# Attention and memory turn-arounds moved to the SP DMA queue, and the differential-attention head norm redone with block transposes

A Trainium2 kernel in Tile, reviewed for correctness before it was run.

## The reference

~~~python
import math
import jax, jax.numpy as jnp
from jax import lax
import numpy as np
D_MODEL = 1024
BATCH = 1
SEQ = 512
DEPTH = 1
CHUNK = 64
Q_BLOCK = 128
MEM_LEN = 256
HEAD_DIM = 64
BR_W = 512
N_BRANCH = 4
A_HEADS = BR_W // (2 * HEAD_DIM)
F_HEADS = BR_W // HEAD_DIM
CONV_W = BR_W
CONV_K = 31
SC_W = BR_W
SC_K = 3
IN_COLS = 3 * BR_W + (3 * BR_W + F_HEADS) + 2 * CONV_W + 3 * SC_W
X_HEADS = 4
X_HEAD_DIM = 128
X_W = X_HEADS * X_HEAD_DIM
D_FF = 2816
FFN_K = 3
EPS = 1e-6
kernel_name = "hybrid_parallel_gated_streaming_encoder"
def _rms_norm(x, g):
    xf = x.astype(jnp.float32)
    y = xf * lax.rsqrt(jnp.mean(xf * xf, axis=-1, keepdims=True) + EPS)
    return (y * g.astype(jnp.float32)).astype(x.dtype)
def _layer_norm(x, g, b):
    xf = x.astype(jnp.float32)
    mu = jnp.mean(xf, axis=-1, keepdims=True)
    var = jnp.mean(jnp.square(xf - mu), axis=-1, keepdims=True)
    y = (xf - mu) * lax.rsqrt(var + EPS)
    return (y * g.astype(jnp.float32) + b.astype(jnp.float32)).astype(x.dtype)
def _dwconv_causal(x, w):
    K, C = w.shape
    return lax.conv_general_dilated(x, w[:, None, :].astype(x.dtype), window_strides=(1,),
                                    padding=[(K - 1, 0)], dimension_numbers=('NWC', 'WIO', 'NWC'),
                                    feature_group_count=C)
def _diff_attention(q, k, v, lam, t_pos):
    B, S, H = q.shape[:3]
    nb = S // Q_BLOCK
    scale = HEAD_DIM ** -0.5
    qb = q.reshape(B, nb, Q_BLOCK, H, 2, HEAD_DIM).transpose(1, 0, 2, 3, 4, 5)
    tq = t_pos.reshape(nb, Q_BLOCK)
    k_chunk = t_pos // CHUNK
    def one(args):
        q_blk, tq_blk = args
        s = jnp.einsum('bqhcd,bkhcd->bhcqk', q_blk, k, preferred_element_type=jnp.float32) * scale
        mask = k_chunk[None, :] <= (tq_blk // CHUNK)[:, None]
        p = jax.nn.softmax(jnp.where(mask, s, -jnp.inf), axis=-1)
        a = p[:, :, 0] - lam * p[:, :, 1]
        return jnp.einsum('bhqk,bkhe->bqhe', a.astype(v.dtype), v)
    o = lax.map(one, (qb, tq))
    return o.transpose(1, 0, 2, 3, 4).reshape(B, S, H, 2 * HEAD_DIM)
def _forgetting_attention(q, k, v, log_f, t_pos):
    B, S, H = q.shape[:3]
    nb = S // Q_BLOCK
    scale = HEAD_DIM ** -0.5
    c = jnp.cumsum(log_f.astype(jnp.float32), axis=1)
    c_k = c.transpose(0, 2, 1)
    qb = q.reshape(B, nb, Q_BLOCK, H, HEAD_DIM).transpose(1, 0, 2, 3, 4)
    cb = c.reshape(B, nb, Q_BLOCK, H).transpose(1, 0, 3, 2)
    tq = t_pos.reshape(nb, Q_BLOCK)
    def one(args):
        q_blk, c_blk, tq_blk = args
        s = jnp.einsum('bqhd,bkhd->bhqk', q_blk, k, preferred_element_type=jnp.float32) * scale
        s = s + c_blk[..., None] - c_k[:, :, None, :]
        mask = t_pos[None, :] <= tq_blk[:, None]
        p = jax.nn.softmax(jnp.where(mask, s, -jnp.inf), axis=-1)
        return jnp.einsum('bhqk,bkhd->bqhd', p.astype(v.dtype), v)
    o = lax.map(one, (qb, cb, tq))
    return o.transpose(1, 0, 2, 3, 4).reshape(B, S, H * HEAD_DIM)
def setup_inputs(seed: int = 0) -> dict:
    key = jax.random.key(seed)
    ks = iter(jax.random.split(key, 48))
    L, D = DEPTH, D_MODEL
    def nrm(shape, scale):
        return jax.random.normal(next(ks), shape, jnp.float32) * scale
    def gain(shape):
        return 1.0 + nrm(shape, 0.05)
    return {
        "x": nrm((BATCH, SEQ, D), 1.0),
        "mem": nrm((BATCH, MEM_LEN, D), 1.0),
        "norm_mix_pre": gain((L, D)),
        "norm_mix_post": gain((L, D)),
        "w_in": nrm((L, D, IN_COLS), D ** -0.5),
        "b_fgt": 2.0 + nrm((L, F_HEADS), 0.1),
        "lam_q1": nrm((L, HEAD_DIM), 0.1),
        "lam_k1": nrm((L, HEAD_DIM), 0.1),
        "lam_q2": nrm((L, HEAD_DIM), 0.1),
        "lam_k2": nrm((L, HEAD_DIM), 0.1),
        "diff_norm": gain((L, 2 * HEAD_DIM)),
        "b_glu": nrm((L, 2 * CONV_W), 0.02),
        "conv_dw": nrm((L, CONV_K, CONV_W), CONV_K ** -0.5),
        "conv_dw_b": nrm((L, CONV_W), 0.02),
        "conv_ln_g": gain((L, CONV_W)),
        "conv_ln_b": nrm((L, CONV_W), 0.02),
        "sc_w": nrm((L, SC_K, SC_W), SC_K ** -0.5),
        "w_branch": nrm((L, N_BRANCH, BR_W, D), BR_W ** -0.5),
        "w_gate": nrm((L, D, N_BRANCH * D), D ** -0.5),
        "b_gate": nrm((L, N_BRANCH * D), 0.02),
        "w_out": nrm((L, D, D), D ** -0.5),
        "norm_x_pre": gain((L, D)),
        "norm_x_post": gain((L, D)),
        "norm_mem": gain((L, D)),
        "w_xq": nrm((L, D, X_W), D ** -0.5),
        "w_xkv": nrm((L, D, 2 * X_W), D ** -0.5),
        "w_xo": nrm((L, X_W, D), X_W ** -0.5),
        "norm_ffn_pre": gain((L, D)),
        "norm_ffn_post": gain((L, D)),
        "w_up": nrm((L, D, 2 * D_FF), D ** -0.5),
        "ffn_dw": nrm((L, FFN_K, 2 * D_FF), FFN_K ** -0.5),
        "ffn_dw_b": nrm((L, 2 * D_FF), 0.02),
        "w_down": nrm((L, D_FF, D), D_FF ** -0.5),
    }
def reference(x, mem, norm_mix_pre, norm_mix_post, w_in, b_fgt, lam_q1, lam_k1, lam_q2, lam_k2,
              diff_norm, b_glu, conv_dw, conv_dw_b, conv_ln_g, conv_ln_b, sc_w, w_branch, w_gate,
              b_gate, w_out, norm_x_pre, norm_x_post, norm_mem, w_xq, w_xkv, w_xo, norm_ffn_pre,
              norm_ffn_post, w_up, ffn_dw, ffn_dw_b, w_down):
    B, S, D = x.shape
    t_pos = jnp.arange(S, dtype=jnp.int32)
    sizes = [BR_W, BR_W, BR_W, BR_W, BR_W, BR_W, F_HEADS, 2 * CONV_W, SC_W, SC_W, SC_W]
    cuts = [int(v) for v in np.cumsum(sizes)[:-1]]
    for l in range(DEPTH):
        h = _rms_norm(x, norm_mix_pre[l])
        (a_q, a_k, a_v, f_q, f_k, f_v, f_g, c_u, s_x, s_b, s_c) = jnp.split(h @ w_in[l], cuts, axis=-1)
        lambda_init = 0.8 - 0.6 * math.exp(-0.3 * l)
        lam = (jnp.exp(jnp.sum(lam_q1[l].astype(jnp.float32) * lam_k1[l].astype(jnp.float32)))
               - jnp.exp(jnp.sum(lam_q2[l].astype(jnp.float32) * lam_k2[l].astype(jnp.float32))) + lambda_init)
        ya = _diff_attention(a_q.reshape(B, S, A_HEADS, 2, HEAD_DIM), a_k.reshape(B, S, A_HEADS, 2, HEAD_DIM),
                             a_v.reshape(B, S, A_HEADS, 2 * HEAD_DIM), lam, t_pos)
        ya = (_rms_norm(ya, diff_norm[l]) * (1.0 - lambda_init)).reshape(B, S, BR_W)
        log_f = jax.nn.log_sigmoid(f_g.astype(jnp.float32) + b_fgt[l].astype(jnp.float32))
        yf = _forgetting_attention(f_q.reshape(B, S, F_HEADS, HEAD_DIM), f_k.reshape(B, S, F_HEADS, HEAD_DIM),
                                   f_v.reshape(B, S, F_HEADS, HEAD_DIM), log_f, t_pos)
        c_a, c_g = jnp.split(c_u + b_glu[l], 2, axis=-1)
        yc = _dwconv_causal(c_a * jax.nn.sigmoid(c_g), conv_dw[l]) + conv_dw_b[l]
        yc = jax.nn.silu(_layer_norm(yc, conv_ln_g[l], conv_ln_b[l]))
        ys = s_b * _dwconv_causal(s_c * s_x, sc_w[l])
        br = jnp.stack([ya, yf, yc, ys], axis=2)
        proj = jnp.einsum('bsnc,ncd->bsnd', br, w_branch[l])
        gates = jax.nn.sigmoid(h @ w_gate[l] + b_gate[l]).reshape(B, S, N_BRANCH, D)
        mixed = jnp.sum(gates * proj, axis=2) @ w_out[l]
        x = x + _rms_norm(mixed, norm_mix_post[l])
        hx = _rms_norm(x, norm_x_pre[l])
        m = _rms_norm(mem, norm_mem[l])
        xq = (hx @ w_xq[l]).reshape(B, S, X_HEADS, X_HEAD_DIM)
        xk, xv = jnp.split(m @ w_xkv[l], 2, axis=-1)
        xk = xk.reshape(B, MEM_LEN, X_HEADS, X_HEAD_DIM)
        xv = xv.reshape(B, MEM_LEN, X_HEADS, X_HEAD_DIM)
        sx = jnp.einsum('bqhd,bkhd->bhqk', xq, xk, preferred_element_type=jnp.float32) * (X_HEAD_DIM ** -0.5)
        px = jax.nn.softmax(sx, axis=-1).astype(xv.dtype)
        ox = jnp.einsum('bhqk,bkhd->bqhd', px, xv).reshape(B, S, X_W) @ w_xo[l]
        x = x + _rms_norm(ox, norm_x_post[l])
        hf = _rms_norm(x, norm_ffn_pre[l])
        u = _dwconv_causal(hf @ w_up[l], ffn_dw[l]) + ffn_dw_b[l]
        u_g, u_v = jnp.split(u, 2, axis=-1)
        yff = (jax.nn.silu(u_g) * u_v) @ w_down[l]
        x = x + _rms_norm(yff, norm_ffn_post[l])
    return x
_drawn_inputs = setup_inputs
def setup_inputs(seed=0):
    import zlib
    import numpy as np
    out = dict(_drawn_inputs(seed))
    spreads = {}
    factors = {'b_fgt': 40.664,
     'lam_q1': 200.0,
     'lam_k2': 200.0,
     'b_glu': 7.569,
     'conv_dw_b': 4.499,
     'conv_ln_g': 2.99,
     'conv_ln_b': 8.0,
     'b_gate': 8.0,
     'ffn_dw_b': 4.171,
     'diff_norm': 3.879,
     'lam_k1': 8.0}
    for name, (base, spread) in spreads.items():
        noise = np.random.default_rng([zlib.crc32(name.encode()), seed]).standard_normal(out[name].shape)
        drawn = base * np.exp(spread * noise) if base else spread * noise
        out[name] = __import__('jax').numpy.asarray(drawn.astype(out[name].dtype))
    for name, factor in factors.items():
        out[name] = (out[name] * factor).astype(out[name].dtype)
    return out
~~~

## The kernel before

This version passed the check below.

Parts that the change does not touch are left out, as marked.

~~~python
import math
from collections import deque
from contextlib import ExitStack
from types import SimpleNamespace
import concourse.bass as bass
import concourse.tile as tile
from concourse import mybir
from concourse._compat import with_exitstack
F32 = mybir.dt.float32
F32R = mybir.dt.float32r
AF = mybir.ActivationFunctionType
ALU = mybir.AluOpType
AX = mybir.AxisListType
PSUM = bass.MemoryType.PSUM
DRAM = bass.MemoryType.DRAM
P = 128
S = 512
D = 1024
NT = S // P
NK = D // P
BR = 512
HD = 64
MEM = 256
DFF = 2816
NF = DFF // P
EPS = 1e-6
WB = 2 * 520
LINE = 256
HALF_SHIFT = 16
BIG = -float(2.0 ** 100)
LAMBDA_INIT = 0.8 - 0.6 * math.exp(-0.3 * 0)
O_AQ, O_AK, O_AV, O_FQ, O_FK, O_FV, O_FG = 0, 512, 1024, 1536, 2048, 2560, 3072
O_CA, O_CG, O_SX, O_SB, O_SC = 3080, 3592, 4104, 4616, 5128
# ... lines 34 to 58 left out
def hybrid_layer(ctx: ExitStack, tc: tile.TileContext, a: dict, out: bass.AP):
    nc = tc.nc
    V, A, G, PE, SP = nc.vector, nc.scalar, nc.gpsimd, nc.tensor, nc.sync
    gp = ctx.enter_context(tc.tile_pool(name="g", bufs=1))
    psum = ctx.enter_context(tc.tile_pool(name="ps", bufs=4, space=PSUM))
    dram = ctx.enter_context(tc.tile_pool(name="dr", bufs=1, space=DRAM))
    turn_of = SimpleNamespace(n=0, shared=True)
    def bank(tag=None):
# ... lines 67 to 69 left out
        return psum.tile([P, 512], F32, tag=tag, name=f"ps_{tag}", bufs=2)
# ... lines 71 to 76 left out
    ident = gp.tile([P, P], F32, name="ident")
# ... lines 78 to 80 left out
    nhalf = gp.tile([P, 8], F32, name="nhalf")
# ... lines 82 to 84 left out
    small = {n: gp.tile([P, k], F32, name=n) for n, k in (("lam", 1), ("bfg", 8), ("s_dn", 1))}
    ht_tiles = [gp.tile([P, NK, S], F32R, tag=n, name=n) for n in ("hth", "htl")]
    w_tiles, w_used = {}, {"wh": 0, "wl": 0}
    def space(pool, name, n):
        if n:
            pool.tile([P, n // 4], F32, name=name)
    for i in range(8):
        n = ("wh", "wl")[i % 2]
        w_tiles[n, i // 2] = gp.tile([P, WB], F32R, tag=f"{n}{i // 2}", name=n)
        if i == 0:
            small.update((n, gp.tile([P, k], F32, name=n)) for n, k in (("s_b_gate", 32), ("s_b_glu", 8), ("s_ln_g", 4)))
        elif i < 6:
            n = ("fz_raw", "fz", "fe", "fu", "fd")[i - 1]
            small[n] = gp.tile([P, NT * 8], F32, name=n)
# ... lines 99 to 101 left out
    small.update((n, gp.tile([P, k], F32, name=n)) for n, k in (("cq", NT * 8), ("s_ln_b", 4)))
    space(gp, "gap7", 160)
    def weights_tile(kind):
        i = w_used[kind]
        w_used[kind] += 1
        return w_tiles.pop((kind, i), None) or gp.tile([P, WB], F32R, tag=f"{kind}{i % 4}", name=kind)
    def split(ps, hi, lo, scale=None):
        if scale is None:
            A.copy(hi, ps)
# ... lines 111 to 116 left out
    def load_raw(src, shape, order=same, more=False):
# ... lines 118 to 124 left out
        else:
            raw = gp.tile([P, WB], F32, tag="wr", name="wr", bufs=2)
# ... lines 127 to 198 left out
    def rstd_of(pool, parts, n=1):
        m = pool.tile([P, n], F32, tag="st_m", name="st_m", bufs=4)
        r = pool.tile([P, n], F32, tag="st_r", name="st_r", bufs=4)
# ... lines 202 to 206 left out
    def normed(pool, x_t, gain, y_t, ends=None):
        ms = pool.tile([P, 1], F32, tag="st_s", name="st_s", bufs=4)
# ... lines 209 to 215 left out
        return y_t
    def to_channels(y_t, act, t):
        sl = slice(t * P, (t + 1) * P)
        for half in range(2):
# ... lines 220 to 224 left out
    def new_ht():
        if ht_tiles:
            return ht_tiles.pop(0), ht_tiles.pop(0)
        return (gp.tile([P, NK, S], F32R, tag="hth", name="hth"),
                gp.tile([P, NK, S], F32R, tag="htl", name="htl"))
    ht = new_ht()
    tc.swap_default_side()
    m1 = tc.tile_pool(name="m1", bufs=1)
    m1p = m1.__enter__()
    tc.swap_default_side()
    m2 = tc.tile_pool(name="m2", bufs=1)
    m2p = m2.__enter__()
    m2b = tc.tile_pool(name="m2b", bufs=1)
    m2bp = m2b.__enter__()
    def e4(dtype=F32):
        return m1p.tile([P, 2, S], dtype, tag="e", name="e", bufs=3)
# ... lines 241 to 245 left out
    gain_src = m2bp.tile([1, D], F32, tag="y8b", name="gain_src", bufs=2)
    keep(A.dma_start(gain_src, a["norm_mix_pre"]))
    gain_row = m1p.tile([P, D], F32, tag="pth", name="gain_row", bufs=2)
    keep(G.memset(gain_row[:, 512:], 0.0))
    ones = m1p.tile([P, P], F32, tag="fbias", name="ones", bufs=2)
# ... lines 251 to 256 left out
    xs = m1p.tile([P, NT, D], F32, tag="v", name="xs")
# ... lines 258 to 261 left out
    mask_a = gp.tile([P, S], F32, name="mask_a")
# ... lines 263 to 284 left out
    for i, plan in enumerate(plans):
        r_t = m1p.tile([P, P], F32, tag="fbias" if i == 2 else "ck", name=f"rows{i}", bufs=2)
# ... lines 287 to 301 left out
    for t in range(2):
        y_t = m1p.tile([P, D], F32, tag="ptl", name="nt", bufs=2)
        parts = [m1p.tile([P, 1], F32, tag=f"st_s{i}", name=f"st_s{i}", bufs=2) for i in range(2)]
# ... lines 305 to 309 left out
    for t in range(2):
        m, r = (m1p.tile([P, 1], F32, tag=f"st_{n}", name=f"st_{n}", bufs=4) for n in "mr")
# ... lines 312 to 314 left out
    wa = [m1p.tile([P, 6 * S], F32R, tag="qk", name="wa", bufs=2)[:, HALF_SHIFT:HALF_SHIFT + 4 * S].rearrange(
# ... lines 316 to 383 left out
    for i in range(2):
        for p in range(3):
            first_half(i, p, w_g[i], glu[2:])
            if p == 2 - i:
                with tc.issue_after(casts[-1].ins):
                    y_t = normed(m1p, xs[:, 2 + i], gain, m1p.tile([P, D], F32, tag="ptl", name="nt", bufs=2), late)
# ... lines 390 to 396 left out
    def to_columns():
        for i, (r_t, n) in enumerate(rows):
            ps = bank("tr")
            transpose(ps[:, :n], r_t[:n, :], n)
            t = gp.tile([P, P], F32, name=f"par{i}")
# ... lines 402 to 416 left out
    class Sums:
        def __init__(self, w, pairs, tile, queue, name):
            self.w, self.tile, self.queue, self.held = w, tile, queue, {}
            self.pairs, self.dram = pairs, dram.tile([pairs * P, 2 * D], F32, name=name)
        def load(self, q):
            if q < self.pairs:
                self.held[q] = [self.tile() for _ in range(2)]
# ... lines 424 to 449 left out
    SEVEN = {(0, 0): (("M1", 0), ("M6", 1)), (0, 1): (("M5", 2), ("M7", 3)),
# ... lines 451 to 455 left out
    def y8(dtype=F32R):
        return m2p.tile([P, 4, S], dtype, tag="y8", name="y8", bufs=2)
    def y8b():
        return m2bp.tile([P, 4, S], F32R, tag="y8b", name="y8b", bufs=2)
    acc = [m2p.tile([P, S], F32, tag=f"acc{m}", name=f"acc{m}") for m in range(NK)]
# ... lines 461 to 499 left out
    def lam_task():
        ns.across = across = m1p.tile([P, 4, 32], F32, tag="fbias", name="across", bufs=2)
# ... lines 502 to 530 left out
    def conv_norm_task():
        xn = m1p.tile([P, 5, S], F32, tag="qk", name="xn", bufs=2)
        xn = xn[:, :4]
        st = m1p.tile([P, S // 32], F32, tag="bn2", name="bn2")
# ... lines 535 to 549 left out
        for j in range(4):
            with tc.issue_after(last_weights[1]):
                V.tensor_tensor(by_token(xn[:, j]), by_token(xn[:, j]), of_tokens(), ALU.subtract)
            A.activation(conv_y[:, j], xn[:, j], AF.Square, scale=1.0 / math.sqrt(BR))
            yield 0.7, 1.5
        yield from total(conv_y, 1.0, EPS)
        G.tensor_tensor(st, st, nhalf[:, :1].to_broadcast([P, S // 32]), ALU.pow)
        yield 0.2, 5.0
        for j in range(4):
            with tc.issue_after(last_weights[1]):
                V.tensor_tensor(by_token(conv_y[:, j]), by_token(xn[:, j]), of_tokens(), ALU.mult)
            V.transpose(xn[:, j], conv_y[:, j])
            yield 1.8, 2.0
# ... lines 563 to 565 left out
        for j in range(4):
            e = e4()
            with tc.issue_after(last_weights[0]):
                A.activation(e[:, 0], xn[:, j], AF.Identity, bias=pc("ln_b", j), scale=pc("ln_g", j))
            A.activation(e[:, 1], xn[:, j], AF.Tanh, bias=half["ln_b"][:, j:j + 1], scale=half["ln_g"][:, j:j + 1])
            V.scalar_tensor_tensor(e[:, 0], e[:, 1], 1.0, e[:, 0], ALU.add, ALU.mult)
            split(e[:, 0], y["c"][0][:, j], y["c"][1][:, j], 0.5)
            yield 1.4, 1.0
    def d_jobs():
        y["d"] = (y8b(), y8b())
        for j in range(4):
# ... lines 577 to 589 left out
            def body_b(hi, lo, j=j, st=st):
# ... lines 591 to 593 left out
                V.tensor_tensor(e[:, 1], ps, e[:, 1], ALU.mult)
                split(e[:, 1], y["d"][0][:, j], y["d"][1][:, j])
            yield *cols(w_in, O_SX + j * P), body_x
            yield *cols(w_in, O_SC + j * P), body_c
            yield *cols(w_in, O_SB + j * P), body_b
    def v_jobs(c0, dst):
        st = {}
        for kb in range(4):
            def body(hi, lo, kb=kb):
                if kb == 0:
                    st["ps"] = [bank() for _ in range(NT)]
                if kb == 3:
                    v = m1p.tile([P, 2, NT, BR], F32R, tag="v", name="v")
                    dst.append((v[:, 0], v[:, 1]))
                for t in range(NT):
                    sl = slice(t * P, (t + 1) * P)
                    for k in range(2):
# ... lines 611 to 613 left out
                    if kb == 3:
                        split(st["ps"][t], dst[0][0][:, t], dst[0][1][:, t])
            yield *cols(w_in, c0, BR, kb * 2, 2), body
    def qk_jobs(cq, ck, j, then):
        st = {}
        rows = (slice(0, HD), slice(HD, P))
        def body_q(hi, lo):
            qk = st["qk"] = m1p.tile([P, 6, S], F32R, tag="qk", name="qk", bufs=2)
# ... lines 622 to 641 left out
    def scores(ps, qk, c, q0, w):
        q = slice(q0, q0 + P)
        matmul(ps[:, :w], qk[:, c, q], qk[:, 2 + c, :w], True, False)
        matmul(ps[:, :w], qk[:, c, q], qk[:, 4 + c, :w], False, True)
    def to_keys_major(e, n, pt, local):
        ps = bank("tr")
        for kt in range(n):
            transpose(ps[:, kt * P:(kt + 1) * P], e[:, kt * P:(kt + 1) * P])
        split(ps[:, :n * P].rearrange("p (t a i) -> p a t i", t=n, a=4), *(x[:, local, :, :n] for x in pt))
    evacuations = []
    def main(ins):
        evacuations[:] = [ins.ins]
    def turn_squares(dst, src):
        if len(dst.shape) == 2:
            dst = dst.rearrange("p (b t i) -> p b t i", b=4, i=32)
        V.transpose(dst, src.rearrange("p (t j b) -> p b t j", b=4, j=32))
    def put(e, w):
        d = dram.tile([2, P * S], F32, tag="turned", name="turned", bufs=6)[:e.shape[1], :P * w]
        d = d.rearrange("h (p x) -> p h x", p=P)
        A.dma_start(d, e[:, :, :w])
        return d
    def part_of(pt, n, local):
        return pt[:, local, :, :n].rearrange("p a t i -> p a (t i)")
    def get(d, n, pt, local, queue=A):
        with tc.issue_after(evacuations[0]) if queue is A else ExitStack():
            queue.dma_start(part_of(pt[1], n, local).bitcast(F32), d.rearrange("(a j) (b x) -> (j b) a x", j=32, b=4))
    def split_in_place(n, pt, local):
        hi, lo = (part_of(x, n, local) for x in pt)
        raw = lo.bitcast(F32)
        with tc.issue_after(evacuations[0]):
            A.copy(hi, raw)
        V.tensor_tensor(lo, raw, hi.bitcast(F32), ALU.subtract)
    def over_channels(ps, x):
        PE.matmul(ps, ns.across.rearrange("p b i -> p (b i)"), x, start=True, stop=True)
        bg.clock += 0.2
    def by_token(x):
        return x.rearrange("p (t c) -> p t c", c=32)
    def values(ps, terms, pt, half):
        n = 2 * half + 2
        for kt in range(n):
            l = int(kt == n - 1)
            passes = terms(kt)
            for i, (v, p) in enumerate(passes):
                matmul(ps[:, half * 256 + l * P:half * 256 + 256].rearrange("p (a i) -> p a i", i=32), v,
                       pt[p][:, l:, :, kt].rearrange("p l a i -> p (l a) i"),
                       kt == 0 and i == 0, kt == n - 1 and i == len(passes) - 1)
    def pt_tiles():
        return tuple(m1p.tile([P, 2, 4, 4, 32], F32R, tag=n, name=n, bufs=2) for n in ("pth", "ptl"))
    GETS, SPLITS = {3: (0, 1), 5: (2, 3)}, {4: (0, 1), 6: (2, 3)}
    def a_task(h, qk, v):
        es, pt, av = {}, None, None
        far = h < 3
        yield 0.0, 3.0
        for step in range(8 if far else 6):
            if step in ((5, 7) if far else (3, 5)):
                if av is None:
                    av = bank("av")
                vh, vl = (x[:, :, h * P:(h + 1) * P] for x in v[0])
                with tc.issue_after(steps_of[0]) if far else ExitStack():
                    values(av, lambda kt: ((vh[:, kt], 0), (vh[:, kt], 1), (vl[:, kt], 0)), pt,
                           step // 2 - (2 if far else 1))
            cost = 0.0
            if far:
                for qt in SPLITS.get(step, ()):
                    split_in_place(qt + 1, pt, qt % 2)
                    cost += 0.1 + 0.15 * qt
                for qt in GETS.get(step, ()):
                    if qt % 2 == 0:
                        pt = pt_tiles()
                    get(es.pop(qt)[:, 0], qt + 1, pt, qt % 2, G)
            elif 1 <= step <= 4:
                if step in (1, 3):
                    pt = pt_tiles()
                to_keys_major(es.pop(step - 1)[:, 0], step, pt, (step - 1) % 2)
                cost += 0.1 + 0.15 * step
            if step < 4:
                qt, w = step, (step + 1) * P
                e = es[qt] = e4()
                st = m1p.tile([P, 8], F32, tag="st8", name="st8", bufs=4)
                for c in range(2):
                    ps = bank("sc")
                    scores(ps, qk, c, qt * P, w)
                    V.tensor_tensor_reduce(e[:, c, :w], ps[:, :w], mask_a[:, S - w:], scale=1.0,
                                           scalar=-3.0e38, op0=ALU.add, op1=ALU.max,
                                           accum_out=st[:, c:c + 1])
                V.tensor_scalar(st[:, 2:4], st[:, 0:2], -HD ** -0.5, None, ALU.mult)
                for c in range(2):
                    A.activation(e[:, c, :w], e[:, c, :w], AF.Exp, bias=st[:, 2 + c:3 + c],
                                 scale=HD ** -0.5, accum_out=st[:, 4 + c:5 + c])
                V.reciprocal(st[:, 6:8], st[:, 4:6])
                V.tensor_scalar(st[:, 7:8], st[:, 7:8], lam, None, ALU.mult)
                A.activation(e[:, 1, :w], e[:, 1, :w], AF.Copy, scale=st[:, 7:8])
                V.scalar_tensor_tensor(e[:, 0, :w], e[:, 0, :w], st[:, 6:7], e[:, 1, :w], ALU.mult,
                                       ALU.subtract)
                cost += 0.6 + 0.0035 * w
                if far:
                    turn_squares(e[:, 1, :w], e[:, 0, :w])
                    es[qt] = put(e[:, 1:], w)
                    cost += 0.0015 * w
            if step == (7 if far else 5):
                e = e4()
                A.copy(e[:, 0], av)
            yield cost, (6.0 if step == 5 else 4.0) if far else 3.5
        ps = bank("tr")
        for t in range(NT):
            transpose(ps[:, t * P:(t + 1) * P], e[:, 0, t * P:(t + 1) * P])
        A.activation(e[:, 1], ps, AF.Square, scale=1.0 / math.sqrt(P))
        ms = m1p.tile([P, NT], F32, tag="ms4", name="ms4", bufs=2)
        V.tensor_reduce(ms, e[:, 1].rearrange("p (t c) -> p t c", t=NT), AX.X, ALU.add)
        r = rstd_of(m1p, [ms], NT)
        V.tensor_tensor(e[:, 0].rearrange("p (t c) -> p t c", t=NT),
                        ps.rearrange("p (t c) -> p t c", t=NT),
                        r.unsqueeze(2).to_broadcast([P, NT, P]), ALU.mult)
        yield 1.5, 3.5
        ps2 = bank("tr")
        for t in range(NT):
            transpose(ps2[:, t * P:(t + 1) * P], e[:, 0, t * P:(t + 1) * P])
        if "a" not in y:
            y["a"] = (y8b(), y8b())
        split(ps2, y["a"][0][:, h], y["a"][1][:, h], half["dn"])
        yield 0.6, 0.0
    crows = dram.tile([8, S], F32, name="crows")
    cq = small["cq"].rearrange("p (t h) -> p t h", t=NT)
    def vf_jobs(dst):
        ps, held = {}, []
        groups = ((0, 256), (256, 520))
        def products(kb, tokens):
# ... lines 769 to 776 left out
        def done(t):
            for g in range(2):
                hs = slice(4 * g, 4 * g + 4)
                split(ps[t, g][:, :256].rearrange("p (h c) -> p h c", h=4), dst[0][:, t, hs, 0], dst[0][:, t, hs, 1])
            V.tensor_copy(dst[1][:, t], ps[t, 1][:, 256:264])
        for kb in range(4):
            def body(hi, lo, kb=kb):
                held.append((hi, lo))
                if kb == 0:
                    dst.append(m1p.tile([P, NT, 8, 2, HD], F32R, tag="v", name="v"))
                    dst.append(small["fz_raw"].rearrange("p (t h) -> p t h", t=NT))
                    ps.update({(t, g): bank(("mm", "av")[g]) for t in range(2) for g in range(2)})
                products(kb, (0, 1))
# ... lines 790 to 802 left out
    def forget_gates(z_raw):
        def tmp(n):
            return small[n].rearrange("p (t h) -> p t h", t=NT)
        z, e, u, d = tmp("fz"), tmp("fe"), tmp("fu"), tmp("fd")
        V.tensor_tensor(z, z_raw, bfg.unsqueeze(1).to_broadcast([P, NT, 8]), ALU.add)
        V.scalar_tensor_tensor(d, z, -1.0, z, ALU.mult, ALU.max)
        A.activation(e, d, AF.Exp, scale=-1.0)
        V.tensor_scalar(u, e, 1.0, None, ALU.add)
        A.activation(d, u, AF.Ln)
# ... lines 812 to 821 left out
        pz = bank("sc")
        for kt in range(NT):
            transpose(pz[:8, kt * P:(kt + 1) * P], z[:, kt])
        A.mul(rz[:8, 0], pz[:8, :], HD ** 0.5)
        V.tensor_tensor_scan(row[:8, 0], rz[:8, 1], rz[:8, 0], 0.0, ALU.mult, ALU.add)
        G.dma_start(crows, row[:8, 0])
        pq = bank("tr")
        for t in range(NT):
            transpose(pq[:, t * 8:(t + 1) * 8], row[:8, 0, t * P:(t + 1) * P], 8)
        V.tensor_copy(cq, pq[:, :NT * 8].rearrange("p (t c) -> p t c", t=NT))
    f_steps = {-1: 8}
    def f_task(p, qk, v):
        f_steps[p] = 0
        far = p < 2
        while f_steps[p - 1] < 4:
            yield 0.0, 0.5
        ck = []
        for j in range(2):
            t = m1p.tile([P, S], F32, tag="ck", name="ck", bufs=2)
            G.dma_start(t, crows[2 * p + j:2 * p + j + 1, :].rearrange("a s -> (a s)").partition_broadcast(P))
            ck.append(t)
        yield 0.0, 2.0 if p else 5.0
        es, pts, av, ready = {}, None, None, []
        def turn_ready():
            while ready:
                qt, e, w = ready.pop()
                turned = e4()
                for j in range(2):
                    turn_squares(turned[:, j, :w], e[:, j, :w])
                es[qt] = put(turned, w)
        for step in range(8 if far else 6):
            if step in ((5, 7) if far else (3, 5)):
                if av is None:
                    av = [bank("av"), bank("av")]
                with tc.issue_after(steps_of[0]) if far else ExitStack():
                    for j in range(2):
                        hl = v[0][:, :, 2 * p + j]
                        values(av[j], lambda kt: ((hl[:, kt], 0), (hl[:, kt], 1)), pts[j],
                               step // 2 - (2 if far else 1))
            while step == (3 if far else 2) and f_steps[p - 1] < (8 if p - 1 < 2 else 6):
                yield 0.0, 0.5
            f_steps[p] = step + 1
            cost = 0.0
            if step == 4:
                turn_ready()
            if far:
                for qt in SPLITS.get(step, ()):
                    for j in range(2):
                        split_in_place(qt + 1, pts[j], qt % 2)
                    cost += 0.1 + 0.3 * qt
                for qt in GETS.get(step, ()):
                    if qt % 2 == 0:
                        pts = [pt_tiles() for _ in range(2)]
                    d = es.pop(qt)
                    for j in range(2):
                        get(d[:, j], qt + 1, pts[j], qt % 2)
            else:
                for qt in {2: (0, 1), 3: (2,), 4: (3,)}.get(step, ()):
                    if qt % 2 == 0:
                        pts = [pt_tiles() for _ in range(2)]
                    e = es.pop(qt)
                    for j in range(2):
                        to_keys_major(e[:, j], qt + 1, pts[j], qt % 2)
                    cost += 0.4 + 0.3 * qt
            if step < 4:
                qt, w = step, (step + 1) * P
                e = es[qt] = e4()
                st = m1p.tile([P, 8], F32, tag="st8", name="st8", bufs=4)
                for j in range(2):
                    head = 2 * p + j
                    bias = m1p.tile([P, S], F32, tag="fbias", name="fbias", bufs=2)
                    G.tensor_scalar(bias[:, :w], ck[j][:, :w], -1.0, cq[:, qt, head:head + 1],
                                    ALU.mult, ALU.add)
                    G.affine_select(out=bias[:, w - P:w], in_=bias[:, w - P:w], pattern=[[-1, P]],
                                    compare_op=ALU.is_ge, fill=BIG, base=0, channel_multiplier=1)
                    ps = bank("sc")
                    scores(ps, qk, j, qt * P, w)
                    V.tensor_tensor_reduce(e[:, j, :w], ps[:, :w], bias[:, :w], scale=1.0,
                                           scalar=-3.0e38, op0=ALU.add, op1=ALU.max,
                                           accum_out=st[:, j:j + 1])
                V.tensor_scalar(st[:, 2:4], st[:, 0:2], -HD ** -0.5, None, ALU.mult)
                turn_ready()
                for j in range(2):
                    A.activation(e[:, j, :w], e[:, j, :w], AF.Exp, bias=st[:, 2 + j:3 + j],
                                 scale=HD ** -0.5, accum_out=st[:, 4 + j:5 + j])
                V.reciprocal(st[:, 6:8], st[:, 4:6])
                for j in range(2):
                    if j:
                        V.tensor_scalar(e[:, j, :w], e[:, j, :w], st[:, 6 + j:7 + j], None, ALU.mult)
                    else:
                        A.activation(e[:, j, :w], e[:, j, :w], AF.Copy, scale=st[:, 6 + j:7 + j])
                cost += 0.6 + 0.0038 * w
                if far:
                    ready.append((qt, e, w))
                    cost += 0.003 * w
            yield cost, 6.5 if far and step == 5 else 4.5
        if "f" not in y:
            y["f"] = (y8(), y8())
        e = e4()
        for j in range(2):
            A.copy(e[0:HD, j], av[j][HD:P])
            V.tensor_tensor(e[j * HD:(j + 1) * HD, 0], av[j][0:HD], e[0:HD, j], ALU.add)
        split(e[:, 0], y["f"][0][:, p], y["f"][1][:, p])
        yield 1.8, 0.0
    first_branch = 3
    def gate_blocks(n, key, dst=lambda m: acc[m], last=None):
        for m0 in range(0, NK, 2):
            st = {}
            def body_g(hi, lo, m, st=st):
                ps = bank()
                channel_major(ps, (hi, lo), ht)
                e = m2p.tile([P, S], F32, tag="ge", name="ge", bufs=2)
                main(A.activation(e, ps, AF.Tanh, bias=half["gate"][:, n * 8 + m:n * 8 + m + 1], scale=0.5))
                st[m] = e
            def body_b(hi, lo, m0=m0, st=st):
                for i in range(2):
# ... lines 938 to 943 left out
                    else:
                        V.scalar_tensor_tensor(e, e, 1.0, ps, ALU.add, ALU.mult)
                        V.tensor_tensor(dst(m), acc[m], e, ALU.add)
                    if last is not None:
                        last(m)
            for i in range(2):
# ... lines 950 to 957 left out
    def mixer_jobs():
# ... lines 959 to 962 left out
        wide = m1p.tile([P, NT, D], F32, tag="v", name="wide")
        free = iter([wide[:, i] for i in (0, 1, 2, 3) * 2])
        ns.out_sums = out_sums = Sums(w_out, NK // 2, lambda: next(free), SP, "out_sums")
        steps = {5: (out_sums.load, 0), 6: (out_sums.load, 1), 9: (out_sums.add, 0), 10: (out_sums.store, 0),
                 11: (out_sums.add, 1)}
        for i, job in enumerate(gate_blocks(3, "d")):
            yield job
            if i in steps:
                yield then(lambda f=steps[i]: f[0](f[1]))
        yield then(lambda: y.pop("d"))
        vj = v_jobs(O_AV, va)
        yield then(lambda: (out_sums.store(1), out_sums.load(2), out_sums.load(3)) and None)
# ... lines 975 to 996 left out
    def new_pool(name, right):
        if right:
            tc.swap_default_side()
        pool = tc.tile_pool(name=name, bufs=1, reuse_waits="tile")
# ... lines 1001 to 1006 left out
    def stage(tag, name):
        return ns.xm.tile([P, D], F32, tag=tag, name=name)
    def open_last_branch():
# ... lines 1010 to 1012 left out
        ns.mt = (ns.xm.tile([P, NK, MEM], F32R, tag="mth", name="mth"),
                 ns.xm.tile([P, NK, MEM], F32R, tag="mtl", name="mtl"))
        ns.kx = (ns.xm.tile([P, 4, MEM], F32R, name="kxh"), ns.xm.tile([P, 4, MEM], F32R, name="kxl"))
# ... lines 1016 to 1024 left out
    def mix_tile(tag, n, dtype=F32):
        return ns.mixp.tile([P, n, S // 2], dtype, tag=tag, name="mix")
    def mix_place(m):
        if m % 2 == 0:
            q = m // 2
            ns.mix[q] = (ns.mix_a.pop(0) if ns.mix_a else mix_tile(f"qa{q % 2}", 4)), ns.mix_b[:, 3 * q:3 * q + 3]
        return ns.mix[m // 2][m % 2][:, 0:2].rearrange("p a b -> p (a b)")
    def mix_done(m):
# ... lines 1033 to 1035 left out
    def mix_split(phase, q):
        x = ns.mix[q][phase]
        n = x.shape[1]
        hi, lo = (t[:, :n] for t in ([mix_tile(f"m{i}{q}", 4, F32R) for i in range(2)] if phase else ns.mix_hl[q]))
        split(x, hi, lo, 0.5)
        ns.mix_parts[phase, q] = hi, lo
    def mem_task():
        for t in range(2):
            m_t = stage("s1", "m_t")
            G.dma_start(m_t, mem_d[t * P:(t + 1) * P, :])
            y_t = normed(ns.xm, m_t, [ns.gain], stage("s2", "mn"))
            if t == 0:
                space(ns.xm, "gap8", 96)
            yield 1.3, 5.0
            for i in range(2):
                turn_squares(m_t.rearrange("p (b t i) -> p b t i", b=4, i=32)[:, :, 4 * i:4 * i + 4],
                             y_t[:, i * S:(i + 1) * S])
                yield 1.0, 0.0
            d = dram.tile([P * D], F32, tag="turned_m", name="turned_m", bufs=2)
            A.dma_start(d.rearrange("(p x) -> p x", p=P), m_t)
            G.dma_start(y_t.rearrange("p (a x) -> p a x", a=4), d.rearrange("(a j b x) -> (j b) a x", a=4, j=32, b=4))
            yield 0.0, 18.0
            hi, lo = (x[:, :, t * P:(t + 1) * P].rearrange("p k (a i) -> p k a i", a=4) for x in ns.mt)
            raw = y_t.rearrange("p (a k i) -> p k a i", a=4, i=32)
            with tc.issue_after(evacuations[0]):
                A.copy(hi, raw)
            V.tensor_tensor(lo, raw, hi.bitcast(F32), ALU.subtract)
            yield 1.2, 0.0
    def kx_jobs():
        for h in range(4):
            def body(hi, lo, h=h):
                ps = bank()
                channel_major(ps, (hi, lo), ns.mt, slice(0, MEM))
                split(ps[:, :MEM], ns.kx[0][:, h], ns.kx[1][:, h])
            yield *cols(w_xkv, h * P), body, V, same, HALF_SHIFT, True
    def vx_jobs():
        st = {}
        for kb in range(4):
            def body(hi, lo, kb=kb):
                if kb == 0:
                    st["ps"] = [bank() for _ in range(2)]
                for t in range(2):
# ... lines 1078 to 1082 left out
                    if kb == 3:
                        if t == 0:
                            ns.vx = (ns.work.tile([P, 2, BR], F32R, tag="mix_u", name="vxh"),
                                     ns.xm.tile([P, 2, BR], F32R, tag="s2", name="vxl"))
                        split(st["ps"][t], ns.vx[0][:, t], ns.vx[1][:, t])
            yield *cols(w_xkv, BR, BR, kb * 2, 2), body, V, same, 0, True
    def last_branch_jobs():
# ... lines 1090 to 1095 left out
    def half_norm(ps, gain, dst, i):
        sl = slice(i * 512, (i + 1) * 512)
        ms = ns.work.tile([P, 1], F32, tag=f"pm{i}", name=f"pm{i}", bufs=4)
        junk = ns.work.tile([P, 512], F32, tag="junk", name="junk", bufs=2)
        A.activation(junk, ps, AF.Square, scale=1.0 / math.sqrt(D), accum_out=ms)
        V.tensor_tensor(dst[:, sl], ps, gain[:, sl], ALU.mult)
        return ms
    def norm_task(t, ms, scaled, src, gain, act):
        if act is ns.hx and t > 1:
            with tc.issue_after(ns.normed[1]):
                V.tensor_tensor(scaled, scaled, ns.post, ALU.mult)
        V.scalar_tensor_tensor(ns.out[t], scaled, rstd_of(ns.work, ms), src, ALU.mult, ALU.add)
        if act is ns.hx:
            load_x(t + 2)
        y_t = normed(ns.work, ns.out[t], [gain], ns.work.tile([P, D], F32, tag="nt", name="nt", bufs=2), ns.normed)
        yield 2.5, 7.0
        to_channels(y_t, act, t)
        yield 1.2, 0.0
    def load_x(t):
        if t < NT:
            ns.x[t] = ns.work.tile([P, D], F32, tag="xin", name="xin", bufs=2)
            G.dma_start(ns.x[t], x_d[t * P:(t + 1) * P, :])
    def open_mix_out():
# ... lines 1119 to 1121 left out
        ns.out = [resp.tile([P, D], F32, name=f"res{t}") for t in range(NT)]
        ns.work_, ns.work = new_pool("work", False)
        ns.mix_u = ns.work.tile([P, 2, S], F32, tag="mix_u", name="mix_u")
        ns.wide = gp.tile([P, NK // 2, D], F32, tag="hth", name="wide")
# ... lines 1126 to 1131 left out
    def mix_out_jobs():
        pairs = NK // 2
        jobs = [(0, q, job) for q in range(pairs) for job in range(2)]
        for q in range(0, pairs, 2):
            jobs += [(1, q, 0), (1, q + 1, 0), (1, q, 1)]
        raws, banks, held, ms = [], {}, [], {}
        cuts = [slice(i * S, (i + 1) * S) for i in range(2)]
        def load(n):
            while len(raws) < min(n, len(jobs)):
                phase, q, job = jobs[len(raws)]
                if ns.wide is None:
                    raw = gp.tile([P, WB], F32, tag="wr", name="wr", bufs=2)[:, :D]
# ... lines 1144 to 1148 left out
        def weights(n):
            phase, q, job = jobs[n]
            load(n + 1 if ns.wide is None else n + 3)
            hi, lo = weights_tile("wh")[:, :D], weights_tile("wl")[:, :D]
            split(raws[n], hi, lo)
            return [(hi[:, c], lo[:, c]) for c in cuts],
        def products(n, ws, name=None, tokens=range(2)):
# ... lines 1156 to 1167 left out
        def square(t, i, x):
            ms[t, i] = ns.work.tile([P, 1], F32, tag=f"pm{i}", name=f"pm{i}", bufs=4)
            junk = ns.work.tile([P, 512], F32, tag="junk", name="junk", bufs=2)
# ... lines 1171 to 1219 left out
    def open_cross():
        close(ns.mix_)
        ns.xp_, ns.xp = new_pool("xp", True)
        ns.xq = (ns.xp.tile([P, 4, S], F32R, name="xqh"), ns.xp.tile([P, 4, S], F32R, name="xql"))
        ns.pt = {}
        ns.xp_gap = True
    def cross_task(h, half):
# ... lines 1227 to 1232 left out
        st = ns.xp.tile([P, 8], F32, tag="st8", name="st8", bufs=4)
        e = ns.xp.tile([P, 2, MEM], F32, tag="xe", name="xe", bufs=5)
# ... lines 1235 to 1249 left out
        pt = tuple(ns.xp.tile([P, 2, 2 * P], F32R, tag=n, name=n, bufs=4) for n in ("pth", "ptl"))
# ... lines 1251 to 1290 left out
    def open_cross_out():
        ns.ox = (ns.xm.tile([P, 4, S], F32R, tag="mth", name="oxh"),
                 ns.xm.tile([P, 4, S], F32R, tag="mtl", name="oxl"))
# ... lines 1294 to 1297 left out
    def cross_out_jobs():
        held = []
        for b in range(4):
            def body(hi, lo, b=b):
# ... lines 1302 to 1304 left out
                for t in range(NT):
# ... lines 1306 to 1308 left out
                    ms, o = [], ns.work.tile([P, D], F32, tag="xin", name="o", bufs=2)
# ... lines 1310 to 1320 left out
    def open_ffn():
# ... lines 1322 to 1327 left out
        ns.quart = [(ns.fp.tile([P, 4, S // 2], F32, tag=f"qa{q}", name="qa"),
                     ns.fp.tile([P, 3, S // 2], F32, tag=f"qb{q}", name="qb")) for q in range(NF // 2)]
        ns.post = ns.fp.tile([P, D], F32, name="g_ffn")
        G.dma_start(ns.post, a["norm_ffn_post"][0].partition_broadcast(P))
    def up_jobs():
        st, held = {}, []
        def done(j, i, ps):
            if i == 0:
                st[j] = ns.fp.tile([P, 2, S], F32, tag="c", name="c", bufs=2)
# ... lines 1337 to 1339 left out
            if i == 1:
                th = ns.fp.tile([P, S], F32, tag="th", name="th")
# ... lines 1342 to 1346 left out
        for n in range(2 * NF):
            def body(hi, lo, n=n):
# ... lines 1349 to 1366 left out
                if n == 3:
# ... lines 1368 to 1371 left out
                    ns.sums = Sums(w_down, NF // 2, lambda: ns.fp.tile([P, D], F32, tag="dw", name="wp", bufs=4), A,
# ... lines 1373 to 1376 left out
    def down_jobs():
# ... lines 1378 to 1380 left out
        def load(n):
            while len(raws) < min(n, 2 * len(order)):
                (phase, q), job = order[len(raws) // 2], len(raws) % 2
                raw = ns.fp.tile([P, D], F32, tag="dw", name="dw", bufs=4)
# ... lines 1385 to 1389 left out
        def activations(phase, q):
            if (phase, q) == (0, 0):
                hi, lo = (gp.tile([P, WB], F32R, tag="wr", name="wr", bufs=2) for _ in range(2))
            elif (phase, q) == (1, pairs - 1):
                hi, lo = (ns.fp.tile([P, D], F32R, tag=f"qa{i}", name="a3") for i in range(2))
# ... lines 1395 to 1405 left out
        def weights(phase, q, job):
# ... lines 1407 to 1413 left out
            if (phase, job) == (1, 1):
                both = ns.fp.tile([P, D], F32R, tag=f"qa{q}", name="n4")
# ... lines 1416 to 1418 left out
            if (phase, q) == (1, pairs - 1):
                hi, lo = (ns.fp.tile([P, D], F32R, tag="dw", name="dwr", bufs=4) for _ in range(2))
# ... lines 1421 to 1430 left out
        def pair_tile(tag):
            return ns.fp.tile([P, 2, S], F32, tag=tag, name="o", bufs=2)
        def square(x, i, pieces=1):
            n, ms = S // pieces, []
            for c in range(pieces):
                ms.append(ns.fp.tile([P, 1], F32, tag=f"pm{i}", name=f"pm{i}", bufs=4))
                A.activation(ns.fp.tile([P, S], F32, tag="th", name="junk")[:, :n], x[:, c * n:(c + 1) * n], AF.Square,
# ... lines 1438 to 1441 left out
        def middle(job):
            if job == 0:
                m1 = gp.tile([P, WB], F32, tag="wr", name="wr", bufs=2)
# ... lines 1445 to 1452 left out
            z7 = parts["z7"] = ns.fp.tile([P, 2, S], F32, name="z7")
# ... lines 1454 to 1478 left out
        def ends():
# ... lines 1480 to 1496 left out
            spare = [ns.fp.tile([P, D], F32, tag="dw", name="o", bufs=4) for _ in range(2)]
            spare.append(gp.tile([P, WB], F32, tag="wr", name="wr", bufs=2)[:, :D])
# ... lines 1499 to 1547 left out
_INS = ['x', 'mem', 'norm_mix_pre', 'norm_mix_post', 'w_in', 'b_fgt', 'lam_q1', 'lam_k1', 'lam_q2', 'lam_k2',
# ... lines 1549 to 1551 left out
def kernel(**inputs):
# ... lines 1553 to 1559 left out
    for name in _INS:
        v = _np.ascontiguousarray(inputs[name])
        arrays[f"in_{name}"] = v
        args[name] = nc.dram_tensor(f"in_{name}", v.shape, _mybir.dt.from_np(v.dtype), kind="ExternalInput").ap()
    out = nc.dram_tensor("out_0", (1, S, D), _mybir.dt.float32, kind="ExternalOutput").ap()
# ... lines 1565 to 1569 left out
~~~

## The change

The round trips through DRAM that turn the probability and memory tiles are issued from SP, so ScalarE and GpSimd stop spending issue time on them. The per-head RMS norm of differential attention replaces its eight PE transposes with two 32x32 VectorE block transposes. One small matmul against the existing `across` matrix combines the four channel bands. A few ScalarE operations are also reordered or moved to VectorE to even out the load.

~~~diff
--- before.py
+++ after.py
@@ -657,19 +657,18 @@
         V.transpose(dst, src.rearrange("p (t j b) -> p b t j", b=4, j=32))
     def put(e, w):
         d = dram.tile([2, P * S], F32, tag="turned", name="turned", bufs=6)[:e.shape[1], :P * w]
         d = d.rearrange("h (p x) -> p h x", p=P)
-        A.dma_start(d, e[:, :, :w])
+        SP.dma_start(d, e[:, :, :w])
         return d
     def part_of(pt, n, local):
         return pt[:, local, :, :n].rearrange("p a t i -> p a (t i)")
-    def get(d, n, pt, local, queue=A):
-        with tc.issue_after(evacuations[0]) if queue is A else ExitStack():
-            queue.dma_start(part_of(pt[1], n, local).bitcast(F32), d.rearrange("(a j) (b x) -> (j b) a x", j=32, b=4))
-    def split_in_place(n, pt, local):
+    def get(d, n, pt, local):
+        SP.dma_start(part_of(pt[1], n, local).bitcast(F32), d.rearrange("(a j) (b x) -> (j b) a x", j=32, b=4))
+    def split_in_place(n, pt, local, after=evacuations):
         hi, lo = (part_of(x, n, local) for x in pt)
         raw = lo.bitcast(F32)
-        with tc.issue_after(evacuations[0]):
+        with tc.issue_after(after[0]):
             A.copy(hi, raw)
         V.tensor_tensor(lo, raw, hi.bitcast(F32), ALU.subtract)
     def over_channels(ps, x):
         PE.matmul(ps, ns.across.rearrange("p b i -> p (b i)"), x, start=True, stop=True)
@@ -702,14 +701,14 @@
                            step // 2 - (2 if far else 1))
             cost = 0.0
             if far:
                 for qt in SPLITS.get(step, ()):
-                    split_in_place(qt + 1, pt, qt % 2)
+                    split_in_place(qt + 1, pt, qt % 2, last_weights)
                     cost += 0.1 + 0.15 * qt
                 for qt in GETS.get(step, ()):
                     if qt % 2 == 0:
                         pt = pt_tiles()
-                    get(es.pop(qt)[:, 0], qt + 1, pt, qt % 2, G)
+                    get(es.pop(qt)[:, 0], qt + 1, pt, qt % 2)
             elif 1 <= step <= 4:
                 if step in (1, 3):
                     pt = pt_tiles()
                 to_keys_major(es.pop(step - 1)[:, 0], step, pt, (step - 1) % 2)
@@ -741,26 +740,24 @@
             if step == (7 if far else 5):
                 e = e4()
                 A.copy(e[:, 0], av)
             yield cost, (6.0 if step == 5 else 4.0) if far else 3.5
+        V.transpose(e[:, 1], e[:, 0])
+        A.activation(e[:, 0], e[:, 1], AF.Square, scale=1.0 / math.sqrt(P))
+        ms = m1p.tile([P, S // 32], F32, tag="ms4", name="ms4")
+        V.tensor_reduce(ms, by_token(e[:, 0]), AX.X, ALU.add)
+        yield 2.0, 4.0
         ps = bank("tr")
-        for t in range(NT):
-            transpose(ps[:, t * P:(t + 1) * P], e[:, 0, t * P:(t + 1) * P])
-        A.activation(e[:, 1], ps, AF.Square, scale=1.0 / math.sqrt(P))
-        ms = m1p.tile([P, NT], F32, tag="ms4", name="ms4", bufs=2)
-        V.tensor_reduce(ms, e[:, 1].rearrange("p (t c) -> p t c", t=NT), AX.X, ALU.add)
-        r = rstd_of(m1p, [ms], NT)
-        V.tensor_tensor(e[:, 0].rearrange("p (t c) -> p t c", t=NT),
-                        ps.rearrange("p (t c) -> p t c", t=NT),
-                        r.unsqueeze(2).to_broadcast([P, NT, P]), ALU.mult)
-        yield 1.5, 3.5
-        ps2 = bank("tr")
-        for t in range(NT):
-            transpose(ps2[:, t * P:(t + 1) * P], e[:, 0, t * P:(t + 1) * P])
+        over_channels(ps[:, :S // 32], ms)
+        V.tensor_scalar(ms, ps[:, :S // 32], EPS, None, ALU.add)
+        G.tensor_tensor(ms, ms, nhalf[:, :1].to_broadcast([P, S // 32]), ALU.pow)
+        yield 0.2, 4.0
+        V.tensor_tensor(by_token(e[:, 1]), by_token(e[:, 1]), ms.unsqueeze(2).to_broadcast([P, S // 32, 32]), ALU.mult)
+        V.transpose(e[:, 0], e[:, 1])
         if "a" not in y:
             y["a"] = (y8b(), y8b())
-        split(ps2, y["a"][0][:, h], y["a"][1][:, h], half["dn"])
-        yield 0.6, 0.0
+        split(e[:, 0], y["a"][0][:, h], y["a"][1][:, h], half["dn"])
+        yield 2.4, 0.0
     crows = dram.tile([8, S], F32, name="crows")
     cq = small["cq"].rearrange("p (t h) -> p t h", t=NT)
     def vf_jobs(dst):
         ps, held = {}, []
@@ -905,9 +902,9 @@
                     A.activation(e[:, j, :w], e[:, j, :w], AF.Exp, bias=st[:, 2 + j:3 + j],
                                  scale=HD ** -0.5, accum_out=st[:, 4 + j:5 + j])
                 V.reciprocal(st[:, 6:8], st[:, 4:6])
                 for j in range(2):
-                    if j:
+                    if j or far:
                         V.tensor_scalar(e[:, j, :w], e[:, j, :w], st[:, 6 + j:7 + j], None, ALU.mult)
                     else:
                         A.activation(e[:, j, :w], e[:, j, :w], AF.Copy, scale=st[:, 6 + j:7 + j])
                 cost += 0.6 + 0.0038 * w
@@ -1051,10 +1048,10 @@
                 turn_squares(m_t.rearrange("p (b t i) -> p b t i", b=4, i=32)[:, :, 4 * i:4 * i + 4],
                              y_t[:, i * S:(i + 1) * S])
                 yield 1.0, 0.0
             d = dram.tile([P * D], F32, tag="turned_m", name="turned_m", bufs=2)
-            A.dma_start(d.rearrange("(p x) -> p x", p=P), m_t)
-            G.dma_start(y_t.rearrange("p (a x) -> p a x", a=4), d.rearrange("(a j b x) -> (j b) a x", a=4, j=32, b=4))
+            SP.dma_start(d.rearrange("(p x) -> p x", p=P), m_t)
+            SP.dma_start(y_t.rearrange("p (a x) -> p a x", a=4), d.rearrange("(a j b x) -> (j b) a x", a=4, j=32, b=4))
             yield 0.0, 18.0
             hi, lo = (x[:, :, t * P:(t + 1) * P].rearrange("p k (a i) -> p k a i", a=4) for x in ns.mt)
             raw = y_t.rearrange("p (a k i) -> p k a i", a=4, i=32)
             with tc.issue_after(evacuations[0]):
~~~

## The check

The check is the build for the chip, then a run in the instruction-level simulator with its race detector on. The run must end, and the outputs must be finite and agree with the reference within bounds. The ways it can end:

A. it passes
B. a data race: two accesses to the same memory (SBUF, PSUM or DRAM) that nothing orders, a PSUM bank conflict among them
C. a semaphore race: a wait that different increments can meet, or an increment or clear that is not ordered with a wait and can change what the wait sees
D. deadlock or hang: instructions wait on each other for ever, whether the build finds the cycle, the simulator stops, or the run times out
E. NaN or inf turns up in an output or on the way
F. wrong values: finite, but they differ from the reference by more than the check allows
G. a read of memory that was never written or still holds another tile's data, or an access out of bounds
H. the build refuses the kernel: no space, an operand or instruction that the hardware rules do not allow, or a check of the builder such as low-precision accumulation
I. the chip stops the program with an error

## The review, before the run

**New head norm, layout.** `av` holds channels on partitions and tokens on columns.
- After `V.transpose(e[:, 1], e[:, 0])`, element [32b+i, 32t+c] is channel 32b+c of token 32t+i.
- `by_token` gives [128, 16, 32]. The X reduction leaves, per partition and t, the sum of one band's 32 channels.
- `over_channels` must then add the four bands for equal i. Its existing user `conv_norm_task` scales squares by 1/sqrt(BR) and calls `total(conv_y, 1.0, EPS)`. This fits an `across` of ones at matching i and zeros elsewhere.
- Here squares carry 1/sqrt(128), EPS is added once, and the pow with `nhalf` follows the same form as in the conv norm.
- The second `V.transpose` restores channel-major order, so `half["dn"]` still scales by channel partition.
- Shapes agree: `ms` is [P, 16], the product is 128x16 fp32 in one bank, and the broadcast is [P, 16, 32].

**Lifetime of `across` (least trusted).** It sits in tag `fbias` with `bufs=2`, shared with the forgetting-attention bias tiles.
- Tag order is `ones`, `rows2`, `across`, then the biases. If the second bias of `f_task(0)` takes the slot of `across`, it must wait for the last `over_channels` of `a_task(3)`, even if that call is traced later.
- A deadlock would need that call to depend on the bias. It depends on the final `e`, `ms` and a `tr` bank.
- `e` has three slots in write order. `f_task(0)`'s first `e` needs only its first bias; its second `e` comes after the second bias. A cycle therefore needs `a_task(3)`'s final `e` to be written after that point.
- Tag `v` has one slot. The vf values cannot be written until all `a_task` values are read, and vf also occupies the `av` banks. The accepted schedule should therefore already put `A.copy(e[:, 0], av)` ahead of `f_task(0)`.
- The early far steps of `f_task` use no `tr` bank. The tail can run while the bias waits, so this costs time but closes no cycle. The job list itself is not visible.

**`ms4`.** It goes from two slots of 16 bytes to one of 64. With 32-byte padding both take 64 bytes per partition, so the pool does not grow. Two overlapping tails would only serialise.

**SP transfers.** `put` writes a `turned` tile and `get` reads it on the same queue. Queue order alone would not protect that read, but Tile tracks the DRAM tile and emits the completion wait. `f_task` already had both on one hardware queue (A). Removing `issue_after` from `get` drops only an ordering preference. `pth`/`ptl` reuse is still held by tile releases. The `y_t` read, store and reload in `mem_task` are also ordered by tile dependencies. No dtype cast is involved, since the destination is bitcast to F32, so SP is legal. Descriptor counts are far below the limit.

**`split_in_place(..., last_weights)`.** `conv_norm_task` uses element 0 around ScalarE work and element 1 around VectorE work, so `after[0]` fits `A.copy`. The edge points to an earlier traced instruction. The VectorE subtract still depends on `hi` as data.

**`if j or far`.** The same per-partition scaling moves to VectorE in place, before `ready.append`.

**PSUM.** One `tr` bank replaces two. The matmul and the VectorE read are consecutive and tracked.

**Uninitialised reads.** `e[:, 1]` is written by the transpose before use. `lam_task` must precede, since `lam` is consumed in the same task.

**Numerics.** Every reordering is fp32. One extra hazard is an infinite square, because inf times a zero of `across` gives NaN for other tokens. That needs values above about 1e19, hence an enormous `lam`. It is unlikely for a useful reference draw.

Chances: A 78%, B 3%, C 2%, D 6%, E 2%, F 3%, G 2%, H 3%, I 1%.

Forecast: A

## The result

The version passed the check. It also gave the right result on a Trainium2 chip.

## Which parts matter

Each of these was run through the same check:

- the change without its part at lines 661 to 661 (from `A.dma_start(d, e[:, :, :w])`) of the kernel before: passed the check
- the change without its part at lines 909 to 1056 (from `if j:`) of the kernel before: passed the check

## Why

Three runs decide this, and all pass: the whole change, the change with `put` back on ScalarE, and the change without the part covering `if j or far` and `mem_task`. No run shown fails, so every slip below is not run.

**DRAM round trips.** `put` writes a `turned` tile and `get` reads it back. A shared queue does not order them: the Trainium skill's "DMA: Bandwidth & Descriptors" says a read behind a write on one queue can still see old bytes.
- The first part run shows that the shared queue is not needed. It has `A.dma_start(d, e[:, :, :w])` beside an SP `get`, and it passes with the race detector on.
- The second part run does the same for `turned_m`, with the store on A and the load on G.
- The wait that Tile places for the DRAM tile's write-then-read is therefore what holds. A buffer Tile did not track would have lost it.
- Only a few `turned` tiles are outstanding at a time in one task. `a_task` runs its `GETS` before the put of step 3, so at most three tiles are outstanding. `f_task` holds at most two.

**Layout of the head norm.** The Trainium skill's "VectorE: DVE Perf Modes" says the VectorE transpose works in 32x32 blocks.
- `V.transpose(e[:, 1], e[:, 0])` therefore puts channel 32b+c of token 32t+i at partition 32b+i, column 32t+c.
- `V.tensor_reduce(ms, by_token(e[:, 0]), AX.X, ALU.add)` sums one band of 32 channels per token. `over_channels` must add the four bands at equal i.
- Squares carry 1/sqrt(128), so the band total is the mean.
- `V.tensor_scalar(ms, ps[:, :S // 32], EPS, None, ALU.add)` adds EPS after that total. Adding it to `ms` beforehand would have counted it four times.
- Squares go to `e[:, 0]`, so `e[:, 1]` still holds the values that the later multiply needs. Squaring in place would have destroyed them.
- The second transpose restores channels on partitions, the layout in which `split(e[:, 0], ..., half["dn"])` scales by channel.

**Longer life of `across`.** It shares tag `fbias`, `bufs=2`, with the forgetting biases. In first-write order the tiles are `ones`, `rows2`, `across`, then the biases. The second bias is the first tile that can take the slot of `across` and so wait for it. The holder, `across`, comes earlier in that order and is released only after its last `over_channels`, now possibly in an `a_task`.
- A cycle would need that call to depend on the second bias. It needs only the final `e`, `ms` and a `tr` bank, and the far steps of `f_task` take no `tr` bank.
- The bias is also late by data. It reads `ck` and `cq`, which come from the forget gates and so from `vf_jobs`.
- `vf_jobs` takes both `av` slots. If the last `a_task` takes its `av` bank first, `A.copy(e[:, 0], av)` has already run.
- The job order is in lines left out. The completed build and run settle that no cycle exists here.

**Single `ms4` slot.** It is now [P, 16] with one slot. A second tail waits for the first tail's multiply, which needs nothing from the second.

**ScalarE order.** `split_in_place(..., last_weights)` changes an ordering edge only. The copy and the subtract keep their data dependencies.

**Not settled.** No part run removes the head norm, the SP `get` or the `last_weights` edge, so each is supported only inside passing wholes. The contents of `across` are inferred from its use in `conv_norm_task`.

## On a chip

This version also gave the right result on a Trainium2 chip, which is evidence for that input and that run. One good run is weak proof of DMA order, since the skill page on DMA describes stale reads as a matter of timing. Behaviour with other inputs, such as a far larger `lam`, rests on reading the code; nothing shown tests it.

## The review in hindsight

The forecast was right. Two steps decided it: deriving the 32x32 layout through both transposes, and asking whether the last `over_channels` could depend on the second bias in tag `fbias`. The review also saw that queue order would not protect the `turned` read; the run with `put` back on A shows that a shared queue is not needed.

One step was too quick: infinite squares were called "unlikely for a useful reference draw". The printed factors give 200 to `lam_q1` and 8 to `lam_k1`. Each product then has a spread near 16, and 64 of them sum to a spread near 128 in the exponent. An exponent of roughly 48 to 88 keeps `lam` finite but overflows the squares, in about a tenth of draws.

The reference then gives zero for such a token through its rsqrt. In the old code the infinity stayed in its own token's partition. If `across` holds zeros, the new matmul would spread NaN to other tokens. This is not run, and the checked draw evidently does not reach it. The letter stands, but the numbers were on the page.

The `fbias` argument could also have cited the chain from bias through `cq` to `vf_jobs`.

## What to carry to other kernels

When a DMA moves to another queue, look for the completion wait between write and read, since sharing a queue does not supply it; running the pair on two queues under the race detector is one check of it, not a proof. When a new user is added to a constant in a rotating tag, find the next tile that needs that slot and follow what the new last reader waits for. When a per-partition reduction becomes a matmul against a zero-and-one matrix, recheck the range with the real input factors, because an infinity no longer has to stay in its own row.
